# Start-up order of the decoder step: prompt loads and row statistics ahead of the first adaptive-norm block, with the small parameter loads on the scalar queue

A Trainium2 kernel in Tile, reviewed for correctness before it was run.

## The reference

~~~python
import jax, jax.numpy as jnp
from jax import lax
import numpy as np
D_MODEL = 2048
BATCH = 1
SEQ = 1024
DEPTH = 1
DEC_BATCH = 8
DEC_SEQ = 1
PAST_LEN = 8192
PAGE_SIZE = 128
D_MIX = D_MODEL
D_ML = D_MIX // 2
D_CM = D_MIX - D_ML
ML_HEADS = 4
ML_HD = D_ML // ML_HEADS
CM_GROUPS = 4
CM_GD = D_CM // CM_GROUPS
CM_CHUNK = 128
ML_CHUNK = 128
D_IN = 5 * D_ML + 2 * ML_HEADS + 3 * D_CM
EPS = 1e-6
kernel_name = 'hymba_mlstm_chunkmlp_decoder_step'
def rmsnorm(x, g):
    xf = x.astype(jnp.float32)
    y = xf * lax.rsqrt(jnp.mean(xf * xf, axis=-1, keepdims=True) + EPS)
    return (y * g.astype(jnp.float32)).astype(x.dtype)
def layernorm(x, g):
    xf = x.astype(jnp.float32)
    mu = jnp.mean(xf, axis=-1, keepdims=True)
    xc = xf - mu
    y = xc * lax.rsqrt(jnp.mean(xc * xc, axis=-1, keepdims=True) + EPS)
    return (y * g.astype(jnp.float32)).astype(x.dtype)
def mlstm_chunk(carry, inp):
    C, n, m = carry
    q, k, v, ig, lf = inp
    L = q.shape[2]
    b = jnp.cumsum(lf, axis=-1)
    causal = jnp.tril(jnp.ones((L, L), dtype=bool))
    D = jnp.where(causal, b[..., :, None] - b[..., None, :] + ig[..., None, :], -jnp.inf)
    a = b + m[..., None]
    mt = jnp.maximum(a, jnp.max(D, axis=-1))
    w_intra = jnp.exp(D - mt[..., None])
    w_inter = jnp.exp(a - mt)
    s = jnp.einsum('bhtd,bhsd->bhts', q, k) * w_intra
    num = w_inter[..., None] * jnp.einsum('bhvd,bhtd->bhtv', C, q) + jnp.einsum('bhts,bhsv->bhtv', s, v)
    den = w_inter * jnp.einsum('bhd,bhtd->bht', n, q) + jnp.sum(s, axis=-1)
    h = num / jnp.maximum(jnp.abs(den), jnp.exp(-mt))[..., None]
    m_new = mt[..., -1]
    g_end = jnp.exp(b[..., -1:] - b + ig - m_new[..., None])
    decay = jnp.exp(a[..., -1] - m_new)
    C_new = decay[..., None, None] * C + jnp.einsum('bhs,bhsv,bhsd->bhvd', g_end, v, k)
    n_new = decay[..., None] * n + jnp.einsum('bhs,bhsd->bhd', g_end, k)
    return (C_new, n_new, m_new), h
def mlstm(q, k, v, ig, lf, C0, n0, m0):
    B, T, H, d = q.shape
    L = min(ML_CHUNK, T)
    nc = T // L
    c4 = lambda t: t.reshape(B, nc, L, H, t.shape[-1]).transpose(1, 0, 3, 2, 4)
    c3 = lambda t: t.reshape(B, nc, L, H).transpose(1, 0, 3, 2)
    (C1, n1, m1), hs = lax.scan(mlstm_chunk, (C0, n0, m0), (c4(q), c4(k), c4(v), c3(ig), c3(lf)))
    h = hs.transpose(1, 0, 3, 2, 4).reshape(B, T, H, hs.shape[-1])
    return h, C1, n1, m1
def spatial_mix(v, w_s, b_s):
    B, T, G, dg = v.shape
    L = min(CM_CHUNK, T)
    nc = T // L
    w = jnp.where(jnp.tril(jnp.ones((L, L), dtype=bool)), w_s[:, :L, :L], 0)
    vc = v.reshape(B, nc, L, G, dg)
    out = jnp.einsum('gts,bcsgd->bctgd', w, vc) + b_s[:, :L].T[None, None, :, :, None]
    return out.reshape(B, T, G, dg)
def mixer_layer(x, c, C0, n0, m0, g_norm, w_ada, b_ada, w_in, b_igate, b_fgate, g_mh, g_cmv, w_s, b_s, w_out):
    B, T, _ = x.shape
    f32 = jnp.float32
    shift, scale, gate = jnp.split(jax.nn.silu(c) @ w_ada + b_ada, 3, axis=-1)
    h = rmsnorm(x, g_norm) * (1 + scale[:, None, :]) + shift[:, None, :]
    p = h @ w_in
    sizes = [D_ML] * 5 + [ML_HEADS] * 2 + [D_CM] * 3
    offs = [int(o) for o in np.cumsum(sizes)[:-1]]
    q, k, v, o, z_ml, i_pre, f_pre, u, v_cm, z_cm = jnp.split(p, offs, axis=-1)
    heads = lambda t: t.reshape(B, T, ML_HEADS, ML_HD)
    ig = (i_pre + b_igate).astype(f32)
    lf = jax.nn.log_sigmoid((f_pre + b_fgate).astype(f32))
    h_ml, C1, n1, m1 = mlstm(heads(q).astype(f32), heads(k).astype(f32) * (ML_HD ** -0.5),
                             heads(v).astype(f32), ig, lf,
                             C0.astype(f32), n0.astype(f32), m0.astype(f32))
    h_ml = jax.nn.sigmoid(heads(o)) * h_ml.astype(x.dtype)
    h_ml = rmsnorm(h_ml, g_mh.reshape(ML_HEADS, ML_HD)).reshape(B, T, D_ML) * jax.nn.silu(z_ml)
    u = jax.nn.gelu(u)
    v_n = layernorm(jax.nn.gelu(v_cm).reshape(B, T, CM_GROUPS, CM_GD), g_cmv.reshape(CM_GROUPS, CM_GD))
    h_cm = u * spatial_mix(v_n, w_s, b_s).reshape(B, T, D_CM) * jax.nn.silu(z_cm)
    out = jnp.concatenate([h_ml, h_cm], axis=-1) @ w_out
    x = x + gate[:, None, :] * out
    return x, C1, n1, m1, v_n.reshape(B, T, D_CM)
def setup_inputs(seed: int = 0) -> dict:
    key = jax.random.key(seed)
    ks = jax.random.split(key, 24)
    nrm = jax.random.normal
    f32 = jnp.float32
    b_f = jnp.linspace(3.0, 6.0, ML_HEADS, dtype=f32)[None, :] + 0.1 * nrm(ks[12], (DEPTH, ML_HEADS), f32)
    return {
        'x_prompt': nrm(ks[0], (BATCH, SEQ, D_MODEL), f32),
        'x_sample': nrm(ks[1], (DEC_BATCH, DEC_SEQ, D_MODEL), f32),
        'state_C': 0.02 * nrm(ks[2], (DEPTH, DEC_BATCH, ML_HEADS, ML_HD, ML_HD), f32),
        'state_n': 0.02 * nrm(ks[3], (DEPTH, DEC_BATCH, ML_HEADS, ML_HD), f32),
        'state_m': jax.random.uniform(ks[4], (DEPTH, DEC_BATCH, ML_HEADS), f32, 0.0, 2.0),
        'c_prompt': nrm(ks[5], (BATCH, D_MODEL), f32),
        'c_sample': nrm(ks[6], (DEC_BATCH, D_MODEL), f32),
        'g_norm': 1.0 + 0.02 * nrm(ks[7], (DEPTH, D_MODEL), f32),
        'w_ada': 0.5 * D_MODEL ** -0.5 * nrm(ks[8], (DEPTH, D_MODEL, 3 * D_MODEL), f32),
        'b_ada': 0.02 * nrm(ks[9], (DEPTH, 3 * D_MODEL), f32),
        'w_in': D_MODEL ** -0.5 * nrm(ks[10], (DEPTH, D_MODEL, D_IN), f32),
        'b_igate': 0.1 * nrm(ks[11], (DEPTH, ML_HEADS), f32),
        'b_fgate': b_f,
        'g_mh': 1.0 + 0.02 * nrm(ks[13], (DEPTH, D_ML), f32),
        'g_cmv': 1.0 + 0.02 * nrm(ks[14], (DEPTH, D_CM), f32),
        'w_s': CM_CHUNK ** -0.5 * nrm(ks[15], (DEPTH, CM_GROUPS, CM_CHUNK, CM_CHUNK), f32),
        'b_s': 1.0 + 0.1 * nrm(ks[16], (DEPTH, CM_GROUPS, CM_CHUNK), f32),
        'w_out': D_MIX ** -0.5 * nrm(ks[17], (DEPTH, D_MIX, D_MODEL), f32),
        'g_final': 1.0 + 0.02 * nrm(ks[18], (D_MODEL,), f32),
    }
def reference(x_prompt, x_sample, state_C, state_n, state_m, c_prompt, c_sample,
              g_norm, w_ada, b_ada, w_in, b_igate, b_fgate, g_mh, g_cmv, w_s, b_s, w_out, g_final):
    f32 = jnp.float32
    zC = jnp.zeros((BATCH, ML_HEADS, ML_HD, ML_HD), f32)
    zn = jnp.zeros((BATCH, ML_HEADS, ML_HD), f32)
    zm = jnp.zeros((BATCH, ML_HEADS), f32)
    yp, ys = x_prompt, x_sample
    Cp_l, np_l, mp_l, Cs_l, ns_l, ms_l, vs_l = [], [], [], [], [], [], []
    for l in range(DEPTH):
        lp = (g_norm[l], w_ada[l], b_ada[l], w_in[l], b_igate[l], b_fgate[l],
              g_mh[l], g_cmv[l], w_s[l], b_s[l], w_out[l])
        yp, Cp, np_, mp, _ = mixer_layer(yp, c_prompt, zC, zn, zm, *lp)
        ys, Cs, ns, ms, vs = mixer_layer(ys, c_sample, state_C[l], state_n[l], state_m[l], *lp)
        Cp_l.append(Cp); np_l.append(np_); mp_l.append(mp)
        Cs_l.append(Cs); ns_l.append(ns); ms_l.append(ms); vs_l.append(vs)
    y_prompt = rmsnorm(yp, g_final)
    y_sample = rmsnorm(ys, g_final)
    return (y_prompt, y_sample,
            jnp.stack(Cp_l), jnp.stack(np_l), jnp.stack(mp_l),
            jnp.stack(Cs_l), jnp.stack(ns_l), jnp.stack(ms_l), jnp.stack(vs_l))
_drawn_inputs = setup_inputs
def setup_inputs(seed=0):
    import zlib
    import numpy as np
    out = dict(_drawn_inputs(seed))
    spreads = {}
    factors = {'g_mh': 8.0, 'g_cmv': 2.78, 'b_s': 5.746, 'g_final': 2.823}
    for name, (base, spread) in spreads.items():
        noise = np.random.default_rng([zlib.crc32(name.encode()), seed]).standard_normal(out[name].shape)
        drawn = base * np.exp(spread * noise) if base else spread * noise
        out[name] = __import__('jax').numpy.asarray(drawn.astype(out[name].dtype))
    for name, factor in factors.items():
        out[name] = (out[name] * factor).astype(out[name].dtype)
    return out
~~~

## The kernel before

This version passed the check below.

Parts that the change does not touch are left out, as marked.

~~~python
from contextlib import ExitStack
import concourse.bass as bass
import concourse.tile as tile
from concourse import mybir
from concourse.masks import make_identity
from concourse._compat import with_exitstack
F32 = mybir.dt.float32
F32R = mybir.dt.float32r
AF = mybir.ActivationFunctionType
ALU = mybir.AluOpType
AX = mybir.AxisListType
P = 128
DM = 2048
SEQ = 1024
HALF = 512
NB = 8
NH = 4
HD = 256
KT = DM // P
EPS = 1e-6
GC = 0.044715
GS = 0.7978845608028654
BIG = 1.0e30
SEC = {"q": 0, "k": 1024, "v": 2048, "o": 3072, "z": 4096, "u": 5128, "vc": 6152, "zc": 7176}
SPLIT = ["v0", "v1", "v2", "v3", "o0", "o1", "o2", "o3", "vc0", "vc1", "vc2", "vc3", "k0", "q0"]
@with_exitstack
def tile_decoder_step(
    ctx: ExitStack,
    tc: tile.TileContext,
    x_prompt, x_sample, state_C, state_n, state_m, c_prompt, c_sample,
    g_norm, w_ada, b_ada, w_in, b_igate, b_fgate, g_mh, g_cmv, w_s, b_s, w_out, g_final,
    y_prompt, y_sample, nC_p, nn_p, nm_p, nC_s, nn_s, nm_s, nv_s,
):
    nc = tc.nc
    V, A, G, T, S = nc.vector, nc.scalar, nc.gpsimd, nc.tensor, nc.sync
    cp = ctx.enter_context(tc.tile_pool(name="cp", bufs=1))
    hp = ctx.enter_context(tc.tile_pool(name="hp", bufs=KT))
    wp = ctx.enter_context(tc.tile_pool(name="wp", bufs=3))
    gp = ctx.enter_context(tc.tile_pool(name="gp", bufs=15))
    rp = ctx.enter_context(tc.tile_pool(name="rp", bufs=7))
    sp = ctx.enter_context(tc.tile_pool(name="sp", bufs=2))
    dr = ctx.enter_context(tc.tile_pool(name="dr", bufs=1, space=bass.MemoryType.DRAM))
    pp = ctx.enter_context(tc.tile_pool(name="pp", bufs=8, space=bass.MemoryType.PSUM))
    late = tc.keep_in_program_order
    held = [False]
    def pin(ins):
        return late(ins) if held[0] else ins
    uid = [0]
    def nm(s):
        uid[0] += 1
        return f"{s}{uid[0]}"
    def g2(shape, dt=F32):
        return gp.tile(shape, dt, tag="g2", name=nm("g2_"))
    def r1(shape):
        return rp.tile(shape, F32, tag="r1", name=nm("r1_"))
    def sr(shape):
        return rp.tile(shape, F32, tag="sr", name=nm("sr"), bufs=4)
    def sm(shape):
        n = 1
        for d in shape[1:]:
            n *= d
        return sp.tile(shape, F32, tag=f"s{n}", name=nm("s_"), bufs=2 if n >= 32 else 8)
    def psb():
        return pp.tile([P, 512], F32, tag="pp", name=nm("pp_"))
    wada = w_ada[0].rearrange("(k p) f -> p k f", p=P)
    win = w_in[0].rearrange("(k p) f -> p k f", p=P)
    wout = w_out[0].rearrange("(k p) f -> p k f", p=P)
    xp = x_prompt[0].rearrange("(t p) d -> p t d", p=P)
    yp = y_prompt[0].rearrange("(t p) d -> p t d", p=P)
    ident = cp.tile([P, P], F32, tag="ident", name="ident")
    make_identity(nc, ident)
    cs = r1([P, P])
    S.dma_start(cs, c_sample.rearrange("b (k p) -> (b k) p", p=P))
    cc_ = r1([KT, P])
    S.dma_start(cc_, c_prompt.rearrange("b (k p) -> (b k) p", p=P))
    xall = cp.tile([P, 4, DM], F32, tag="yacc", name="x_a")
    prow = r1([P, P])
    G.memset(prow, 0.0)
    bgate = cp.tile([P, 2, 4], F32, tag="bgate", name="bgate")
    S.dma_start(prow[0:48, :], b_ada.rearrange("o (k p) -> (o k) p", p=P))
    S.dma_start(prow[48:64, :], g_norm.rearrange("o (k p) -> (o k) p", p=P))
    S.dma_start(prow[64:72, :], g_mh.rearrange("o (k p) -> (o k) p", p=P))
    S.dma_start(prow[72:80, :], g_cmv.rearrange("o (k p) -> (o k) p", p=P))
    wg = cp.tile([P, KT, 32], F32, tag="wg", name="wg")
    G.memset(wg, 0.0)
    xsb = []
    sgs = r1([P, P])
    A.activation(sgs, cs, AF.Sigmoid)
    V.tensor_tensor(out=cs, in0=cs, in1=sgs, op=ALU.mult)
    sgp = r1([KT, P])
    A.activation(sgp, cc_, AF.Sigmoid)
    V.tensor_tensor(out=cc_, in0=cc_, in1=sgp, op=ALU.mult)
    scT = cp.tile([P, KT, 32], F32, tag="scT", name="scT")
    G.memset(scT, 0.0)
    pt = psb()
    T.transpose(pt[:, 0:P], cs, ident)
    T.transpose(pt[:, P:P + KT], cc_, ident[0:KT, 0:KT])
    V.tensor_copy(scT[:, :, 0:NB], pt[:, 0:P].rearrange("p (b k) -> p k b", b=NB))
    V.tensor_copy(scT[:, :, NB], pt[:, P:P + KT])
    sel9 = cp.tile([P, 16], F32, tag="sel9", name="sel9")
    V.tensor_tensor(out=sel9, in0=ident[:, 0:16], in1=ident[:, 32:48], op=ALU.add)
    V.tensor_tensor(out=sel9, in0=sel9, in1=ident[:, 64:80], op=ALU.add)
    V.tensor_tensor(out=sel9, in0=sel9, in1=ident[:, 96:112], op=ALU.add)
    maskT = cp.tile([P, P], F32, tag="maskT", name="maskT")
    G.memset(maskT, 0.0)
    G.affine_select(out=maskT, in_=maskT, pattern=[[1, P]], compare_op=ALU.is_ge, fill=-BIG, base=0, channel_multiplier=-1)
    mhalf = cp.tile([P, 4], F32, tag="mhalf", name="mhalf")
    G.memset(mhalf, -0.5)
    pfm = cp.tile([P, 80], F32, tag="pfm", name="pfm")
    pt = psb()
    T.transpose(pt[:, 0:P], prow, ident)
    V.tensor_copy(pfm, pt[:, 0:80])
    bada1 = cp.tile([P, KT], F32, tag="bada1", name="bada1")
    V.tensor_scalar(out=bada1, in0=pfm[:, 16:32], scalar1=1.0, scalar2=None, op0=ALU.add)
    gmh = pfm[:, 64:72]
    gcmv = pfm[:, 72:80]
    def rstd_of(ssq, n, mul, w):
        r = sm([P, w])
        G.tensor_scalar(out=r, in0=ssq, scalar1=mul, scalar2=EPS, op0=ALU.mult, op1=ALU.add)
        G.tensor_tensor(out=r, in0=r, in1=mhalf[:, 0:w], op=ALU.pow)
        return r
    shf = cp.tile([P, KT, 9], F32, tag="shf", name="shf")
    scl = cp.tile([P, KT, 9], F32, tag="scl", name="scl")
    gate_d = dr.tile([16, DM], F32, name="gate_d")
    def ada_pair(blk):
        ps = psb()
        raws = []
        for hf in range(2):
            for kq in range(8):
                raw = wp.tile([P, 2, 256], F32, tag="gt", name=nm("gt"), bufs=4) if kq % 4 == 3 else g2([P, 2, 256])
                c0 = (1 - hf) * DM + blk * 256
                late(S.dma_start(raw, wada[:, 2 * kq:2 * kq + 2, c0:c0 + 256]))
                raws.append(raw)
        for hf in range(2):
            for kq in range(8):
                raw = raws.pop(0)
                for g in range(2):
                    j = (2 * kq + g) % 4
                    pin(T.matmul(ps[32 * j:32 * j + 32, hf * 256:hf * 256 + 256], scT[:, 2 * kq + g, :], raw[:, g, :],
                                 start=(kq < 2), stop=(kq >= 6), tile_position=(0, 32 * j)))
            if hf == 0:
                yield
        ab = g2([P, 512])
        V.tensor_copy(ab, ps)
        yield
        pf = psb()
        for i in range(4):
            pin(T.matmul(pf[:, 16 * i:16 * i + 16], ab[:, P * i:P * i + P], sel9, start=True, stop=True))
        pv = pf[:, 0:64].rearrange("p (k r) -> p k r", r=16)[:, :, 0:9]
        kb = slice(2 * blk, 2 * blk + 2)
        bc = lambda t: t.unsqueeze(2).broadcast_to([P, 2, 9])
        V.tensor_tensor(out=scl[:, kb, :], in0=pv[:, 0:2, :], in1=bc(bada1[:, kb]), op=ALU.add)
        V.tensor_tensor(out=scl[:, kb, :], in0=scl[:, kb, :], in1=bc(pfm[:, 48 + 2 * blk:50 + 2 * blk]), op=ALU.mult)
        V.tensor_tensor(out=shf[:, kb, :], in0=pv[:, 2:4, :], in1=bc(pfm[:, kb]), op=ALU.add)
        yield
    def ada_gate(n):
        ps = psb()
        for hf in range(2):
            for kq in range(4):
                raw = wp.tile([P, 4, 256], F32, tag="raw", name=nm("raw"), bufs=3)
                c0 = 2 * DM + n * 512 + hf * 256
                S.dma_start(raw, wada[:, 4 * kq:4 * kq + 4, c0:c0 + 256])
                for g in range(4):
# ... lines 164 to 170 left out
        bb = wp.tile([16, 512], F32, tag="gt", name=nm("gt"), bufs=4)
        late(S.dma_start(bb, b_ada[0:1, 2 * DM + n * 512:2 * DM + n * 512 + 512].partition_broadcast(16)))
        V.tensor_tensor(out=bb, in0=pf[0:16, :], in1=bb, op=ALU.add)
        G.dma_start(gate_d[:, n * 512:n * 512 + 512], bb)
        yield
    hs = cp.tile([P, KT, 32], F32, tag="hs", name="hs")
    G.memset(hs, 0.0)
    def sample_norm():
        part = sm([NB, 4])
        for n in range(4):
            tr = g2([NB, 512])
            A.activation(tr, xsb[n // 2][:, (n % 2) * 512:(n % 2) * 512 + 512], AF.Square, accum_out=part[:, n:n + 1])
        ssq, r = sm([NB, 1]), sm([NB, 1])
        V.tensor_reduce(out=ssq, in_=part, axis=AX.X, op=ALU.add)
        G.tensor_scalar(out=r, in0=ssq, scalar1=1.0 / DM, scalar2=EPS, op0=ALU.mult, op1=ALU.add)
        G.tensor_tensor(out=r, in0=r, in1=mhalf[0:NB, 0:1], op=ALU.pow)
        for n in range(2):
            V.tensor_scalar(out=xsb[n], in0=xsb[n], scalar1=r, scalar2=None, op0=ALU.mult)
    def sample_T():
        pt = psb()
        for kt in range(KT):
            T.transpose(pt[:, kt * NB:kt * NB + NB], xsb[kt // 8][:, (kt % 8) * P:(kt % 8) * P + P], ident[0:NB, 0:NB])
        V.tensor_copy(hs[:, :, 0:NB], pt[:, 0:KT * NB].rearrange("p (k b) -> p k b", b=NB))
    def sample_h():
# ... lines 195 to 206 left out
    def prep_block(blk, xt, half):
        hfs = []
        for i in range(2):
# ... lines 210 to 215 left out
            hi_ = hp.tile([P, HALF + NB], F32R, tag="hhi", name=nm("hhi"))
# ... lines 217 to 221 left out
            lo_ = hp.tile([P, HALF + NB], F32R, tag="hlo", name=nm("hlo"))
            lo = lo_[:, 0:HALF]
            (V if half == 0 else G).tensor_tensor(out=lo, in0=hf, in1=hi.bitcast(F32), op=ALU.subtract)
            hhi[kt], hlo[kt] = hi_, lo_
            hfs.append(hf)
        return hfs
    def gates_mm(blk, hfs):
        if blk == 0:
            gacc[0] = psb()
        for g in range(2):
            kt = 2 * blk + g
            j = kt % 4
            T.matmul(gacc[0][32 * j:32 * j + 32, :], wg[:, kt, :], hfs[g], start=(kt < 4), stop=(kt >= 12), tile_position=(0, 32 * j))
    def gates_block(blk, hfs):
        pg = psb()
        for g in range(4):
            pin(T.matmul(pg[32 * g:32 * g + 32, :], wg[:, 2 * blk + g, :], hfs[g], start=True, stop=True, tile_position=(0, 32 * g)))
        if blk == 0:
            gacc[0] = g2([P, 512])
# ... lines 241 to 243 left out
    psd = dr.tile([P, len(SPLIT) * 256], F32, name="psd")
    psa = dr.tile([NB, len(SPLIT), 256], F32, name="psa")
    psf = dr.tile([18 * 2 * NB, P], F32, name="psf")
# ... lines 247 to 253 left out
    def collect(key, h, aps):
        n = len(order) % 8
        order.append(key + str(h))
        if n == 0:
            fm_[0] = sp.tile([P, 8, 2, NB], F32, tag="fm", name=nm("fm"), bufs=1)
# ... lines 259 to 268 left out
    def wsplit(raw, a, n, over_h=False):
        if over_h:
            hi, lo = (hp.tile([P, HALF + NB], F32R, tag=t, name=nm(t))[:, 0:a * n].rearrange("p (a n) -> p a n", a=a) for t in ("hhi", "hlo"))
        else:
            hi, lo = (wp.tile([P, a, n], F32R, tag=t, name=nm(t), bufs=4) for t in ("whi", "wlo"))
# ... lines 274 to 292 left out
    def load(d):
        raw = wp.tile([P, 4, 256], F32, tag="raw", name=nm("raw"), bufs=3)
        if d[0] == "s":
            key, h, kq, _ = d[1:]
            c0 = SEC[key] + h * 256
            S.dma_start(raw, win[:, 4 * kq:4 * kq + 4, c0:c0 + 256])
            return raw
        k0, n, gated, _ = d[1:]
# ... lines 301 to 330 left out
    def early_piece(key, blk, eng=G):
        raw = wp.tile([P, 2, 256], F32, tag="raw", name=nm("raw"), bufs=3)
        late(eng.dma_start(raw, win[:, 2 * blk:2 * blk + 2, SEC[key]:SEC[key] + 256]))
        return raw
    def section(key, h, token_major, samples, parts=None):
# ... lines 336 to 395 left out
    def sample_only(key, h):
        c0 = SEC[key] + h * 256
        acc = psb()
        for kq in range(4):
            raw = wp.tile([P, 4, 256], F32, tag="raw", name=nm("raw"), bufs=3)
            S.dma_start(raw, win[:, 4 * kq:4 * kq + 4, c0:c0 + 256])
            sample_mm(acc, raw, kq)
            yield
        sample_out(acc, key, h)
        yield
    CT = [cp.tile([P, 2, HD + 1], F32, tag=f"CT{h}", name=f"CT{h}") for h in range(NH)]
    mlast = cp.tile([4, 1], F32, tag="mlast", name="mlast")
# ... lines 408 to 423 left out
    def gates(half):
# ... lines 425 to 433 left out
        V.tensor_tensor(out=pre, in0=pg[:, 0:32].rearrange("p (c g h) -> p c g h", c=4, g=2),
                        in1=bgate.unsqueeze(1).broadcast_to([P, 4, 2, 4]), op=ALU.add)
        row = g2([P, 4, 64])
        G.memset(row, 0.0)
# ... lines 438 to 454 left out
        Q = g2([P, HALF])
# ... lines 456 to 480 left out
    def w_intra(h, gt):
# ... lines 482 to 484 left out
        Pm = gp.tile([P, 512], F32, tag="g2", name=nm("Pm"))
# ... lines 486 to 490 left out
    def ml_k(pt):
        k = []
        for ft in range(2):
            t = g2([P, 512])
            for o, tk in pt[ft]:
                A.activation(t[:, tk], o, AF.Copy, scale=HD ** -0.5)
            k.append(t)
        kt = []
        for pr in range(2):
# ... lines 500 to 505 left out
            V.tensor_copy(t, pk)
            kt.append(t)
        return k, kt
    def ml_q(pt):
        q = []
        for ft in range(2):
            t = g2([P, 512])
            for o, tk in pt[ft]:
                V.tensor_copy(t[:, tk], o)
            q.append(t)
        return q
    def ml_v(pt):
        v = []
        for j in range(2):
            t = g2([P, 2, HD + 1])
            G.memset(t[:, :, HD:HD + 1], 1.0)
            A.copy(t[:, :, 0:HD], pt[j].rearrange("p (a d) -> p a d", a=2))
            v.append(t)
        return v
    def ml_o(pt):
        o = []
        for j in range(2):
            t = g2([P, 512])
            A.activation(t, pt[j], AF.Sigmoid)
            o.append(t)
        return o
    def ml_z(pt, h):
        z = []
        for ft in range(2):
            t = g2([P, 512])
            for o, tk in pt[ft]:
                A.activation(t[:, tk], o, AF.Sigmoid)
                V.scalar_tensor_tensor(out=t[:, tk], in0=o, scalar=gmh[:, 2 * h + ft:2 * h + ft + 1], in1=t[:, tk], op0=ALU.mult, op1=ALU.mult)
            z.append(t)
        return z
    def ml_chain(half, h, k, ktok, v, q, Pm, gt):
# ... lines 542 to 575 left out
    def ml_post(h, num, o, z, gt):
# ... lines 577 to 583 left out
        for c in range(4):
            nv = num[c // 2][:, c % 2, 0:HD]
            V.scalar_tensor_tensor(out=nv, in0=nv, scalar=rd[:, c:c + 1], in1=o[c // 2][:, (c % 2) * 256:(c % 2) * 256 + 256], op0=ALU.mult, op1=ALU.mult)
            tr = r1([P, HD])
            A.activation(tr, nv, AF.Square, accum_out=ssq[:, c:c + 1])
        rs = rstd_of(ssq, 4, 1.0 / HD, 4)
        for c in range(4):
# ... lines 591 to 593 left out
        for vt in range(2):
# ... lines 595 to 597 left out
            V.tensor_tensor(out=z[vt], in0=z[vt], in1=ph, op=ALU.mult)
            hc.append(split(z[vt]))
        return hc
    def split(f):
# ... lines 602 to 606 left out
    wsT = cp.tile([P, NH, P], F32, tag="wsT", name="wsT")
    bsb = cp.tile([P, NH, P], F32, tag="bsb", name="bsb")
    wsr = []
    def cm_load():
        for g in range(NH):
            t = r1([P, P])
            late(S.dma_start(t, w_s[0, g]))
            wsr.append(t)
            late(S.dma_start(bsb[:, g, :], b_s[0, g:g + 1, :].partition_broadcast(P)))
    def cm_consts():
        pw = psb()
# ... lines 618 to 621 left out
    def gelu2(ps, t, hold=lambda i: i):
        if not isinstance(ps, list):
            ps = [(ps, slice(0, t.shape[-1]))]
        for o, tk in ps:
            hold(A.activation(t[:, tk], o, AF.Square))
        V.tensor_scalar(out=t, in0=t, scalar1=GC, scalar2=1.0, op0=ALU.mult, op1=ALU.add)
        for o, tk in ps:
# ... lines 629 to 632 left out
    def cm_v(pt):
        y = []
        mv = sm([P, 4, 2])
        for j in range(2):
            t = g2([P, 512])
            gelu2(pt[j], t)
            for a in range(2):
                st = sm([P, 6])
                V.bn_stats(out=st, in_=t[:, a * 256:a * 256 + 256])
                V.bn_aggr(out=mv[:, 2 * j + a, :], in_=st)
            y.append(t)
        rs = sm([P, 4])
        G.tensor_scalar(out=rs, in0=mv[:, :, 1], scalar1=0.25, scalar2=EPS, op0=ALU.mult, op1=ALU.add)
# ... lines 646 to 653 left out
    def cm_mix(g, y):
        m = []
        for dt in range(2):
# ... lines 657 to 662 left out
            G.tensor_tensor(out=t3, in0=t3, in1=bsb[:, g, :].unsqueeze(1).broadcast_to([P, 4, P]), op=ALU.add)
            m.append(t)
        return m
    def cm_u(pt, m):
# ... lines 667 to 670 left out
    def cm_z(pt, m):
        hc = []
        for dt in range(2):
# ... lines 674 to 677 left out
            V.tensor_tensor(out=m[dt], in0=m[dt], in1=t, op=ALU.mult)
            hc.append(split(m[dt]))
        return hc
    gfin = g_final.rearrange("(o d) -> o d", o=1)
    def gbc(src, n):
        t = wp.tile([P, 512], F32, tag="gt", name=nm("gt"), bufs=4)
        S.dma_start(t, src[:, n * 512:n * 512 + 512].partition_broadcast(P))
        return t
    def wo_mm(hc, sp_, tt, po=None, more=False):
# ... lines 687 to 706 left out
    def fold_x(ya, half, part=None):
        for n in range(4):
            gt = gbc(gate_d[8:9, :], n) if part is not None else last_gate(n)
            for pr in range(2):
                xl = wp.tile([P, 2, 512], F32, tag="xl", name=nm("xl"), bufs=2)
                S.dma_start(xl, xp[:, 4 * half + 2 * pr:4 * half + 2 * pr + 2, n * 512:n * 512 + 512])
                for t2 in range(2):
                    tt = 2 * pr + t2
                    yv = ya[:, tt, n * 512:n * 512 + 512]
                    late(V.tensor_tensor(out=yv, in0=yv, in1=gt, op=ALU.mult))
                    G.tensor_tensor(out=yv, in0=yv, in1=xl[:, t2, :], op=ALU.add)
                    if part is not None:
                        A.activation(xl[:, t2, :], yv, AF.Square, accum_out=part[:, tt, n:n + 1])
                yield
    def finish(ya, half):
        part = sm([P, 4, 4])
        yield from fold_x(ya, half, part)
        ssq = sm([P, 4])
        V.tensor_reduce(out=ssq, in_=part, axis=AX.X, op=ALU.add)
        rs = rstd_of(ssq, 4, 1.0 / DM, 4)
        yield
        for n in range(4):
# ... lines 729 to 735 left out
    def out_proj_last(ya, k0, hc, half, rest, head):
        part = sm([P, 4, 4])
        def add(tt, n, po):
            yv = ya[:, tt, n * 512:n * 512 + 512]
            V.tensor_tensor(out=yv, in0=yv, in1=po, op=ALU.add)
            tr = g2([P, 512])
            A.activation(tr, yv, AF.Square, accum_out=part[:, tt, n:n + 1])
        gf = []
        for n in range(2):
            t = wp.tile([P, 2, 512], F32, tag="xl", name=nm("xl"), bufs=2)
            S.dma_start(t.rearrange("p a c -> p (a c)"), gfin[:, n * 1024:n * 1024 + 1024].partition_broadcast(P))
            gf += [t[:, 0, :], t[:, 1, :]]
        po3 = [wo_mm(rest, head[1], tt, more=True) for tt in range(4)]
# ... lines 749 to 751 left out
        def scale_out(tt, cut):
            ssq = sm([P, 1])
            late(V.tensor_reduce(out=ssq, in_=part[:, tt, :], axis=AX.X, op=ALU.add))
            rs = rstd_of(ssq, 1, 1.0 / DM, 1)
            w_ = 1024 // cut
            for c in range(cut):
# ... lines 758 to 765 left out
        for it in order:
            if it is None:
                sps.append(take("w", k0, 3, True, half)[1])
                continue
            tt, n = it
# ... lines 771 to 781 left out
    gs_d = dr.tile([NB, 8], F32, name="gs_d")
    gv_d = dr.tile([32, HD], F32, name="gv_d")
    cq_d = dr.tile([32, HD], F32, name="cq_d")
    wi_d = dr.tile([1, 32], F32, name="wi_d")
    hc_d = dr.tile([NB, DM], F32, name="hc_d")
    NR = 32
    def s_gates():
        ps = psb()
        for kq in range(4):
            for g in range(4):
                T.matmul(ps[32 * g:32 * g + 32, 0:8], hs[:, 4 * kq + g, :], wg[:, 4 * kq + g, 0:8],
                         start=(kq == 0), stop=(kq == 3), tile_position=(0, 32 * g))
        e = sm([P, 8])
# ... lines 795 to 800 left out
        sg = cp.tile([NR, 8], F32, tag="sg", name="sg")
        sb = cp.tile([NR, 2], F32, tag="sb", name="sb")
        yield
        for h in range(NH):
# ... lines 805 to 807 left out
            late(S.dma_start(sg[r, 2:3], state_m[0, :, h:h + 1]))
            late(S.dma_start(sb[r, 0:1], b_igate[0:1, h:h + 1].partition_broadcast(8)))
            late(S.dma_start(sb[r, 1:2], b_fgate[0:1, h:h + 1].partition_broadcast(8)))
        gst["s"] = (sg, sb)
        yield
    def s_gate_math(sg, sb):
        so = cp.tile([NR, 4], F32, tag="so", name="so")
        t = cp.tile([NR, 6], F32, tag="st", name="st")
# ... lines 816 to 826 left out
        decb = cp.tile([P, NR], F32, tag="decb", name="decb")
        G.dma_start(decb, wi_d.partition_broadcast(P))
        return so, decb
    def s_sum():
# ... lines 831 to 833 left out
        for g in range(4):
            t = r1([NB * n, 256])
            late(S.dma_start(t, v[g, 0:NB * n, :]))
            ts_.append(t)
        yield
        late(V.tensor_tensor(out=ts_[0], in0=ts_[0], in1=ts_[1], op=ALU.add))
# ... lines 840 to 851 left out
    def s_bc(src):
        t = r1([NR, HD])
        for h in range(NH):
            late(S.dma_start(t[8 * h:8 * h + 8, :], src[0:1, h * HD:h * HD + HD].partition_broadcast(8)))
        return t
    def s_silu(z):
# ... lines 858 to 860 left out
    def s_cm():
        vc, u, z = s_row("vc"), s_row("u"), s_row("zc")
        gb = s_bc(g_cmv)
        wb = cp.tile([NR, 2], F32, tag="swb", name="swb")
        for h in range(NH):
            late(S.dma_start(wb[8 * h:8 * h + 8, 0:1], w_s[0, h, 0:1, 0:1].partition_broadcast(8)))
            late(S.dma_start(wb[8 * h:8 * h + 8, 1:2], b_s[0, h:h + 1, 0:1].partition_broadcast(8)))
        yield
        yield
# ... lines 870 to 893 left out
    def s_ml1(so):
# ... lines 895 to 900 left out
        d = cp.tile([NR, 4], F32, tag="sden", name="sden")
        t = r1([NR, HD])
        V.scalar_tensor_tensor(out=t, in0=q, scalar=1.0, in1=k, op0=ALU.mult, op1=ALU.mult, accum_out=d[:, 0:1])
        t = r1([NR, HD])
        V.scalar_tensor_tensor(out=t, in0=q, scalar=1.0, in1=n0, op0=ALU.mult, op1=ALU.mult, accum_out=d[:, 1:2])
        V.tensor_tensor(out=d[:, 0:1], in0=d[:, 0:1], in1=so[:, 2:3], op=ALU.mult)
        V.scalar_tensor_tensor(out=d[:, 1:2], in0=d[:, 1:2], scalar=so[:, 1:2], in1=d[:, 0:1], op0=ALU.mult, op1=ALU.add)
# ... lines 908 to 923 left out
        gvT = cp.tile([P, 64], F32, tag="gvT", name="gvT")
        V.tensor_copy(gvT, pt[:, 0:64])
        V.tensor_scalar(out=v, in0=v, scalar1=d[:, 0:1], scalar2=None, op0=ALU.mult)
        cq = cp.tile([P, 64], F32, tag="cq", name="cq")
        sv.update(d=d, v=v, gvT=gvT, cq=cq)
    def s_state(b, hp_, decb):
        Ct = wp.tile([P, 4, HD], F32, tag="xl", name=nm("xl"), bufs=2)
        late(S.dma_start(Ct, state_C[0, b, 2 * hp_:2 * hp_ + 2].rearrange("h (a p) d -> p (h a) d", p=P)))
        qb, kb = g2([P, 512]), g2([P, 512])
        for t, key in ((qb, "q"), (kb, "k")):
            for hh in range(2):
                src = sample_row(key, 2 * hp_ + hh)[b:b + 1]
                dst = t[:, hh * HD:hh * HD + HD]
                late(S.dma_start(dst if len(src.shape) == 2 else dst.rearrange("p (f c) -> p f c", f=2), src.partition_broadcast(P)))
        yield
        for n in range(4):
            col = ((2 * hp_ + n // 2) * NB + b) * 2 + n % 2
            t = r1([P, HD])
            late(V.scalar_tensor_tensor(out=t, in0=Ct[:, n, :], scalar=1.0, in1=qb[:, n // 2 * HD:n // 2 * HD + HD], op0=ALU.mult, op1=ALU.mult,
                                        accum_out=sv["cq"][:, col:col + 1]))
        yield
        for hh in range(2):
# ... lines 946 to 954 left out
    def s_ml2(so):
# ... lines 956 to 964 left out
        o, z = s_row("o"), s_row("z")
        gb = s_bc(g_mh)
        yield
        yield
# ... lines 969 to 972 left out
        ssq = sm([NR, 1])
        A.activation(t, num, AF.Square, accum_out=ssq)
        rs = sm([NR, 1])
        G.tensor_scalar(out=rs, in0=ssq, scalar1=1.0 / HD, scalar2=EPS, op0=ALU.mult, op1=ALU.add)
# ... lines 977 to 982 left out
    def s_out():
        ts_ = []
        for n in range(4):
            t = g2([NB, 512])
            late(S.dma_start(t, hc_d[:, n * 512:n * 512 + 512]))
            ts_.append(t)
        yield
        yield
# ... lines 991 to 995 left out
        V.tensor_copy(hs[:, :, 0:NB], pt[:, 0:KT * NB].rearrange("p (k b) -> p k b", b=NB))
        part = sm([NB, 4])
        ys = []
        for n in range(4):
            ps = psb()
            for hf in range(2):
                for kq in range(4):
                    raw = wp.tile([P, 4, 256], F32, tag="raw", name=nm("raw"), bufs=3)
                    c0 = n * 512 + hf * 256
                    S.dma_start(raw, wout[:, 4 * kq:4 * kq + 4, c0:c0 + 256])
                    for g in range(4):
                        T.matmul(ps[32 * g:32 * g + 32, hf * 256:hf * 256 + 256], hs[:, 4 * kq + g, :], raw[:, g, :],
                                 start=(kq == 0), stop=(kq == 3), tile_position=(0, 32 * g))
                    yield
            e = g2([P, 512])
            A.copy(e, ps)
            xl = wp.tile([NB, 512], F32, tag="xl", name=nm("xl"), bufs=2)
            late(S.dma_start(xl, x_sample[:, 0, n * 512:n * 512 + 512]))
            gt = wp.tile([NB, 512], F32, tag="gt", name=nm("gt"), bufs=4)
            late(S.dma_start(gt, gate_d[0:NB, n * 512:n * 512 + 512]))
            yield
            p2 = psb()
            late(T.matmul(p2[0:16, :], sel9, e, start=True, stop=True))
            y = g2([NB, 512])
            V.tensor_tensor(out=y, in0=p2[0:NB, :], in1=gt, op=ALU.mult)
            V.tensor_tensor(out=y, in0=y, in1=xl, op=ALU.add)
            t = g2([NB, 512])
            A.activation(t, y, AF.Square, accum_out=part[:, n:n + 1])
            ys.append(y)
        ssq, rs = sm([NB, 1]), sm([NB, 1])
        V.tensor_reduce(out=ssq, in_=part, axis=AX.X, op=ALU.add)
        G.tensor_scalar(out=rs, in0=ssq, scalar1=1.0 / DM, scalar2=EPS, op0=ALU.mult, op1=ALU.add)
        G.tensor_tensor(out=rs, in0=rs, in1=mhalf[0:NB, 0:1], op=ALU.pow)
        for n in range(4):
            gt = wp.tile([NB, 512], F32, tag="gt", name=nm("gt"), bufs=4)
            late(S.dma_start(gt, gfin[:, n * 512:n * 512 + 512].partition_broadcast(NB)))
            yield
            V.scalar_tensor_tensor(out=ys[n], in0=ys[n], scalar=rs, in1=gt, op0=ALU.mult, op1=ALU.mult)
            G.dma_start(y_sample[:, 0, n * 512:n * 512 + 512], ys[n])
    def rstd_rows(part):
        ssq = sm([P, 4])
        V.tensor_reduce(out=ssq, in_=part, axis=AX.X, op=ALU.add)
        r = cp.tile([P, 4], F32, tag="rstdx", name=nm("rstdx"))
        G.tensor_scalar(out=r, in0=ssq, scalar1=1.0 / DM, scalar2=EPS, op0=ALU.mult, op1=ALU.add)
        G.tensor_tensor(out=r, in0=r, in1=mhalf, op=ALU.pow)
        return r
    rstdB = [None]
    def back_a():
        yield from s_gates()
        for key in ("k", "v", "q"):
            yield from sample_only(key, 0)
        for n in range(4):
            yield from ada_gate(n)
        part = sm([P, 4, 4])
        for tt in range(4):
            for n in range(2):
                xl = wp.tile([P, 1024], F32, tag="xl", name=nm("xl"), bufs=2)
                late(S.dma_start(xl, xp[:, 4 + tt, n * 1024:n * 1024 + 1024]))
                yield
                for i in range(2):
                    late(A.activation(xl[:, i * 512:i * 512 + 512], xl[:, i * 512:i * 512 + 512], AF.Square, accum_out=part[:, tt, 2 * n + i:2 * n + i + 1]))
        rstdB[0] = rstd_rows(part)
        yield
    def back_b():
        so, decb = s_gate_math(*gst["s"])
        yield
        yield from s_sum()
        yield from s_ml1(so)
        yield from s_cm()
        g0 = iter(())
        for b in range(NB):
            for hp_ in range(2):
                g1 = s_state(b, hp_, decb)
                for _ in range(2):
                    next(g0, None)
                    next(g1)
                    yield
                g0 = g1
        for _ in g0:
            yield
        yield from s_ml2(so)
        yield from s_out()
    pieces = [[wsplit(early_piece(key, 0), 2, 256)] for key in "kvq"]
    held[0] = True
    ada = ada_pair(0)
    for _ in ada:
        pass
    for tt in range(4):
        late(S.dma_start(xall[:, tt, :], xp[:, tt, :]))
    raws = [early_piece(key, 1, S) for key in "kvq"]
    S.dma_start(wg[:, :, 0:8], win[:, :, 5120:5128])
    for n in range(2):
        xsb.append(wp.tile([NB, 1024], F32, tag="xl", name=nm("xl"), bufs=2))
        S.dma_start(xsb[n], x_sample[:, 0, n * 1024:n * 1024 + 1024])
    S.dma_start(bgate[:, 0, :], b_igate.partition_broadcast(P))
    S.dma_start(bgate[:, 1, :], b_fgate.partition_broadcast(P))
    part = sm([P, 4, 4])
    for tt in range(4):
        for n in range(4):
            tr = psb()
            xv = xall[:, tt, n * 512:n * 512 + 512]
            if n % 2 == 0:
                A.activation(tr, xv, AF.Square, accum_out=part[:, tt, n:n + 1])
            else:
                V.scalar_tensor_tensor(out=tr, in0=xv, scalar=1.0, in1=xv, op0=ALU.mult, op1=ALU.mult, accum_out=part[:, tt, n:n + 1])
    rstdA = rstd_rows(part)
    sample_norm()
    first = [section(key, 0, key == "v", False, pieces[i]) for i, key in enumerate("kvq")]
    got = [None] * 3
    def step(i):
        got[i] = next(first[i])
    stream.extend(plan())
    for blk in range(9):
        if blk > 1:
            for i, raw in enumerate(raws):
                pieces[i].append(wsplit(raw, 2, 256))
            if blk == 8:
                break
            raws = [early_piece(key, blk) for key in "kvq"]
        held[0] = True
        if blk:
            ada = ada_pair(blk)
            next(ada)
        xt = lambda tt: xall[:, tt, blk * 256:blk * 256 + 256]
        for tt in range(4):
            V.tensor_scalar(out=xt(tt), in0=xt(tt), scalar1=rstdA[:, tt:tt + 1], scalar2=None, op0=ALU.mult)
        if blk:
            step(0)
            next(ada)
            step(1)
            next(ada)
        hfs = (hfs if blk % 2 else []) + prep_block(blk, xt, 0)
        if blk:
            step(2)
        if blk % 2:
            gates_block(blk - 1, hfs)
        held[0] = False
        if blk == 1:
            sample_T()
    cm_load()
    for i in range(3):
        step(i)
    class Prep:
        def __init__(self):
            self.x, self.hf = {}, {}
        def load(self, blk):
            xl = wp.tile([P, 4, 256], F32, tag="xl", name=nm("xl"), bufs=2)
            S.dma_start(xl, xp[:, 4:8, blk * 256:blk * 256 + 256])
            for tt in range(4):
                V.tensor_scalar(out=xl[:, tt, :], in0=xl[:, tt, :], scalar1=rstdB[0][:, tt:tt + 1], scalar2=None, op0=ALU.mult)
            self.x[blk] = xl
        def block(self, blk):
            self.hf[blk] = prep_block(blk, lambda tt: self.x[blk][:, tt, :], 1)
            if blk:
                gates_mm(blk - 1, self.hf[blk - 1])
    pend = None
    for half in range(2):
        ya = cp.tile([P, 4, DM], F32, tag="yacc", name=f"yacc{half}")
        for j in range(NH):
            if half == 0 and j == 0:
                k, ktok = ml_k(got[0])
                v = ml_v(got[1])
                q = ml_q(got[2])
                sample_h()
                cm_consts()
                def front():
                    yield from gates(0)
                    gst["Pm"] = w_intra(0, gst["gt"])
                    yield
                bgq[0] = front()
                o = ml_o(run("o", j, True, half))
                z = ml_z(run("z", j, False, half), j)
                for _ in bgq[0]:
                    pass
                gt, Pm = gst["gt"], gst["Pm"]
                bgq[0] = back_a()
                num = ml_chain(half, j, k, ktok, v, q, Pm, gt)
                hc = []
                y = cm_v(run("vc", j, True, half, lambda: hc.extend(ml_post(0, num, o, z, gt))))
            else:
                k, ktok = ml_k(run("k", j, False, half))
                if pend is not None:
# ... lines 1178 to 1191 left out
            if j == 3:
                for _ in bgq[0]:
                    pass
                if half:
                    bgq[0] = fold_x(ya, half)
# ... lines 1197 to 1228 left out
            else:
# ... lines 1230 to 1233 left out
                for _ in bgq[0]:
                    pass
                out_proj_last(ya, 8 + 2 * j, hc, half, hml, head)
_INS = ['x_prompt', 'x_sample', 'state_C', 'state_n', 'state_m', 'c_prompt', 'c_sample', 'g_norm', 'w_ada', 'b_ada',
        'w_in', 'b_igate', 'b_fgate', 'g_mh', 'g_cmv', 'w_s', 'b_s', 'w_out', 'g_final']
_OUTS = [((1, 1024, 2048), 'float32'), ((8, 1, 2048), 'float32'), ((1, 1, 4, 256, 256), 'float32'), ((1, 1, 4, 256), 'float32'),
         ((1, 1, 4), 'float32'), ((1, 8, 4, 256, 256), 'float32'), ((1, 8, 4, 256), 'float32'), ((1, 8, 4), 'float32'),
         ((1, 8, 1, 1024), 'float32')]
def kernel(**inputs):
# ... lines 1243 to 1249 left out
    for name in _INS:
        a = _np.ascontiguousarray(inputs[name])
        arrays[f"in_{name}_dram"] = a
        args.append(nc.dram_tensor(f"in_{name}_dram", a.shape, _mybir.dt.from_np(a.dtype), kind="ExternalInput").ap())
    for i, (shape, dtype) in enumerate(_OUTS):
        dt = _mybir.dt.from_np(_np.dtype(dtype))
        args.append(nc.dram_tensor(f"out_{i}_dram", shape, dt, kind="ExternalOutput").ap())
# ... lines 1257 to 1261 left out
~~~

## The change

The first half of the prompt is loaded at the very start of the sync queue, so that its mean-square statistics run while the first adaptive-norm weights are still arriving. The small conditioning and parameter loads move to the scalar engine's DMA queue so that they do not wait behind the prompt. The statistics are issued before `ada_pair(0)` and kept in program order. The gate-weight, sample and gate-bias loads stay behind the first weight blocks, now in a fixed order.

~~~diff
--- before.py
+++ after.py
@@ -68,20 +68,22 @@
     xp = x_prompt[0].rearrange("(t p) d -> p t d", p=P)
     yp = y_prompt[0].rearrange("(t p) d -> p t d", p=P)
     ident = cp.tile([P, P], F32, tag="ident", name="ident")
     make_identity(nc, ident)
+    xall = cp.tile([P, 4, DM], F32, tag="yacc", name="x_a")
+    for tt in range(4):
+        late(S.dma_start(xall[:, tt, :], xp[:, tt, :]))
     cs = r1([P, P])
-    S.dma_start(cs, c_sample.rearrange("b (k p) -> (b k) p", p=P))
+    A.dma_start(cs, c_sample.rearrange("b (k p) -> (b k) p", p=P))
     cc_ = r1([KT, P])
-    S.dma_start(cc_, c_prompt.rearrange("b (k p) -> (b k) p", p=P))
-    xall = cp.tile([P, 4, DM], F32, tag="yacc", name="x_a")
+    A.dma_start(cc_, c_prompt.rearrange("b (k p) -> (b k) p", p=P))
     prow = r1([P, P])
     G.memset(prow, 0.0)
     bgate = cp.tile([P, 2, 4], F32, tag="bgate", name="bgate")
-    S.dma_start(prow[0:48, :], b_ada.rearrange("o (k p) -> (o k) p", p=P))
-    S.dma_start(prow[48:64, :], g_norm.rearrange("o (k p) -> (o k) p", p=P))
-    S.dma_start(prow[64:72, :], g_mh.rearrange("o (k p) -> (o k) p", p=P))
-    S.dma_start(prow[72:80, :], g_cmv.rearrange("o (k p) -> (o k) p", p=P))
+    A.dma_start(prow[0:48, :], b_ada.rearrange("o (k p) -> (o k) p", p=P))
+    A.dma_start(prow[48:64, :], g_norm.rearrange("o (k p) -> (o k) p", p=P))
+    A.dma_start(prow[64:72, :], g_mh.rearrange("o (k p) -> (o k) p", p=P))
+    A.dma_start(prow[72:80, :], g_cmv.rearrange("o (k p) -> (o k) p", p=P))
     wg = cp.tile([P, KT, 32], F32, tag="wg", name="wg")
     G.memset(wg, 0.0)
     xsb = []
     sgs = r1([P, P])
@@ -1076,30 +1078,28 @@
         yield from s_ml2(so)
         yield from s_out()
     pieces = [[wsplit(early_piece(key, 0), 2, 256)] for key in "kvq"]
     held[0] = True
-    ada = ada_pair(0)
-    for _ in ada:
-        pass
-    for tt in range(4):
-        late(S.dma_start(xall[:, tt, :], xp[:, tt, :]))
-    raws = [early_piece(key, 1, S) for key in "kvq"]
-    S.dma_start(wg[:, :, 0:8], win[:, :, 5120:5128])
-    for n in range(2):
-        xsb.append(wp.tile([NB, 1024], F32, tag="xl", name=nm("xl"), bufs=2))
-        S.dma_start(xsb[n], x_sample[:, 0, n * 1024:n * 1024 + 1024])
-    S.dma_start(bgate[:, 0, :], b_igate.partition_broadcast(P))
-    S.dma_start(bgate[:, 1, :], b_fgate.partition_broadcast(P))
     part = sm([P, 4, 4])
     for tt in range(4):
         for n in range(4):
             tr = psb()
             xv = xall[:, tt, n * 512:n * 512 + 512]
             if n % 2 == 0:
-                A.activation(tr, xv, AF.Square, accum_out=part[:, tt, n:n + 1])
+                late(A.activation(tr, xv, AF.Square, accum_out=part[:, tt, n:n + 1]))
             else:
-                V.scalar_tensor_tensor(out=tr, in0=xv, scalar=1.0, in1=xv, op0=ALU.mult, op1=ALU.mult, accum_out=part[:, tt, n:n + 1])
+                late(V.scalar_tensor_tensor(out=tr, in0=xv, scalar=1.0, in1=xv, op0=ALU.mult, op1=ALU.mult, accum_out=part[:, tt, n:n + 1]))
     rstdA = rstd_rows(part)
+    ada = ada_pair(0)
+    for _ in ada:
+        pass
+    raws = [early_piece(key, 1, S) for key in "kvq"]
+    late(S.dma_start(wg[:, :, 0:8], win[:, :, 5120:5128]))
+    for n in range(2):
+        xsb.append(wp.tile([NB, 1024], F32, tag="xl", name=nm("xl"), bufs=2))
+        late(S.dma_start(xsb[n], x_sample[:, 0, n * 1024:n * 1024 + 1024]))
+    late(S.dma_start(bgate[:, 0, :], b_igate.partition_broadcast(P)))
+    late(S.dma_start(bgate[:, 1, :], b_fgate.partition_broadcast(P)))
     sample_norm()
     first = [section(key, 0, key == "v", False, pieces[i]) for i, key in enumerate("kvq")]
     got = [None] * 3
     def step(i):
~~~

## The check

The check is the build for the chip, then a run in the instruction-level simulator with its race detector on. The run must end, and the outputs must be finite and agree with the reference within bounds. The ways it can end:

A. it passes
B. a data race: two accesses to the same memory (SBUF, PSUM or DRAM) that nothing orders, a PSUM bank conflict among them
C. a semaphore race: a wait that different increments can meet, or an increment or clear that is not ordered with a wait and can change what the wait sees
D. deadlock or hang: instructions wait on each other for ever, whether the build finds the cycle, the simulator stops, or the run times out
E. NaN or inf turns up in an output or on the way
F. wrong values: finite, but they differ from the reference by more than the check allows
G. a read of memory that was never written or still holds another tile's data, or an access out of bounds
H. the build refuses the kernel: no space, an operand or instruction that the hardware rules do not allow, or a check of the builder such as low-precision accumulation
I. the chip stops the program with an error

## The review, before the run

**Names and order in Python.** `late` and `xp` are bound before the new loop over `xall`. `raws`, `xsb` and `rstdA` are all still assigned before the `blk` loop that uses them. No expression changed its operands; only positions, queues and pins differ.

**PSUM slots, the place that deserves the least trust.**
- The `pp` tag has 8 slots. Its first writes used to run: two `pt`, ada `ps` and `pf`, sixteen `tr`. Now they run: two `pt`, sixteen `tr`, then `ps` and `pf`.
- Every accessor of a `pt` or `tr` comes before `ada_pair(0)` in code. `tr` is only a dump for the square and nobody reads it, so each slot frees after one write.
- The pinned matmuls into `ps` now wait, through slot order, for the statistics. Those wait only for `xall`, which is first among the pinned loads on S. No path leads back from `xall` to the matmuls.

**Other pools, counted.**
- `g2` (15): `ada_pair(0)` takes 12 raws and one `ab`. `sample_norm` then adds four, 17 in all, so two must wait for raws. Those raws are consumed by ada matmuls that come earlier in code. The sequence is the same as before.
- `gt` (4): exactly four from `ada_pair(0)`, as before.
- `raw` (3): the three block-0 pieces are consumed by `wsplit` before `early_piece(key, 1, S)` asks for slots.
- `xl` (2): the two `xsb` tiles come first, unchanged.
- `r1` (7): `cs, cc_, prow, sgs, sgp`, in the same order.
- `s16`, `s4` and `rstdx`: `rstd_rows` still precedes `sample_norm`.
- `yacc` (1): `x_a` is still the first holder and `yacc0` comes much later.

Walking the code in order, no new allocation needs a slot whose last user comes later. Pins only add edges from earlier to later code, so they cannot close a cycle where, as here, no slot waits for later code.

**Pinned S queue.** The order is `xall` ×4, sixteen ada raws, three block-1 raws, `wg`, two `xsb`, two `bgate`, then `ada_pair(1)`. The block-1 raws wait for `wsplit` of pieces loaded by G, which depends on nothing behind them on S. `ada_pair(1)` needs `g2` slots from `sample_norm`, whose `xsb` loads sit ahead on the same queue. `wg` waits for its `G.memset` and arrives before `gates_block(0, hfs)`.

**Loads moved to A.** The Trainium skill's "DMA: Bandwidth & Descriptors" allows plain copies from SP or ACT, both on the hardware descriptor path. There is no cast or accumulation here, and shapes are unchanged. `prow` is zeroed by `G.memset` and then four DMAs write disjoint rows 0–79. The overlap with the memset is a tracked write-after-write. Rows 80–127 stay zero, so the transpose reads nothing unwritten. The sigmoids and the pinned squares on A wait for DMA completion in scheduled order; the `cs` and `cc_` loads precede their readers.

**Races.** `xall` is written by DMA, read by the squares, then scaled in place by `V.tensor_scalar(out=xt(tt), ...)`. That is read-after-write, then write-after-read, on one tracked tile. A and V write disjoint columns of `part`, and `rstd_rows` reads them all afterwards. A and V write different `tr` tiles, each a full bank. "PSUM — Partial Sum Buffer" forbids two engines in one bank and quadrant at once, and slot release separates successive users. DMA completion semaphores are generated, and a second hardware-DMA issuer is ordinary use.

**Operand rules.** Both inputs of the pinned `scalar_tensor_tensor` are the same `xv`, so they start in the same quadrant. PSUM outputs are fp32. Pinning an instruction with `accum_out` already happens in `s_state` and `back_a`.

**Numerics.** Every value is computed from the same operands with the same instruction, so outputs should match the passing version.

The remaining doubt is a build-time slot or pin conflict in lines not shown, such as the body of `wsplit`.

Chances: A 91%, B 1%, C 1%, D 4%, E 0.5%, F 0.5%, G 0.5%, H 1%, I 0.5%.

Forecast: A

## The result

The version passed the check. It also gave the right result on a Trainium2 chip.

## Which parts matter

Each of these was run through the same check:

- the change without its part at lines 80 to 83 (from `S.dma_start(prow[0:48, :], b_ada.rearrange("o (k p) -> (o k) p", p=P))`) of the kernel before: passed the check
- the change without its part at lines 1080 to 1091 (from `ada = ada_pair(0)`) of the kernel before: passed the check
- the change without its part at lines 1098 to 1102 (from `A.activation(tr, xv, AF.Square, accum_out=part[:, tt, n:n + 1])`) of the kernel before: was refused by the build ("IndexError: list index out of range /   line 1248, in kernel: tile_decoder_step(tc, *args) /   line 1092, in tile_decoder_step: sample_norm()")

## Why

The change moves work and alters no operand. The points to check are whether every producer still precedes its consumers and whether any slot waits on later work.

**Prompt tile and statistics.** `late(S.dma_start(xall[:, tt, :], xp[:, tt, :]))` now stands near the top. The squares read `xv` later in code, and `V.tensor_scalar(out=xt(tt), in0=xt(tt), scalar1=rstdA[:, tt:tt + 1], ...)` overwrites it later still. That scaling also needs `rstdA`, so it follows the statistics by data as well as by the tracked write-after-read. Dropping the old load without adding the new one would have left `xall` unwritten (not run).

**PSUM.** The tag `pp` has eight slots. After the two `pt`, the sixteen `tr` now come before `ps` and `pf` of `ada_pair(0)`. Each `tr` is written once and never read, so its slot depends on nothing later. The pinned matmuls may wait for the statistics. The statistics wait for `xall`, whose four loads precede the adaptive-norm loads on the sync queue, and for earlier users of the `pp` slots, which all come earlier in code.

**Pinned loads.** `wg`, `xsb` and `bgate` are newly pinned, after the block-1 pieces and ahead of `ada_pair(1)`. `sample_norm()` follows the `xsb` loads in code. The body of `keep_in_program_order` is not printed. If it orders work as named, its edges run from earlier to later code and cannot alone make a loop.

**Parameter rows.** `G.memset(prow, 0.0)` still precedes the four row loads, which fill disjoint rows 0 to 79. With the loads ahead of the memset, the zeros would wipe them (not run). The same holds for `wg`.

**What the runs decide.**
- Leaving out the part at lines 80 to 83 keeps the `prow` loads on sync, and that passed. The check does not need that queue change.
- Leaving out the part at 1080 to 1091 keeps the old block while the new one is added. `ada_pair(0)` then runs twice, before and after the statistics, and `xall` is loaded again. It passed. `xsb` grows to four entries, but both copies of the loop write `xsb[n]` for n of 0 and 1. Entries 2 and 3 are never written in the code shown, so by that reading they take no slot in the two-slot `xl` tag.
- Leaving out the part at 1098 to 1102 removes the old block and never adds the new one. `xsb` stays empty and `sample_norm()` stops with "IndexError: list index out of range". The removal and the re-insertion are one move.

**Not settled.** No run removes only the new pins, or only the early `xall` load, or only the move of `cs` and `cc_` to the scalar queue. The third run stopped in Python, so it says nothing about scheduling. The lines left out, such as the body of `wsplit`, are covered only by the runs.

## On a chip

The result states that this version also gave the right result on a Trainium2 chip, so correctness there is shown for that run. Whether the early statistics save time is shown by nothing; the Trainium skill's "DMA: Bandwidth & Descriptors" says that all issuing queues share the same 16 DMA engines, so moving loads to the scalar queue adds no DMA bandwidth.

## The review in hindsight

The forecast was right. The deciding step was the PSUM count: "Now they run: two `pt`, sixteen `tr`, then `ps` and `pf`", followed by the observation that "Those wait only for `xall`, which is first among the pinned loads on S." That addressed a new dependency the reorder creates, from the pinned matmuls back through the statistics; its "only" leaves out the earlier users of the `pp` slots, which also come earlier in code.

The walk of the pinned sync queue was also useful, because it placed the `xsb` loads ahead of `ada_pair(1)` and so ahead of the work that competes for `g2` slots.

One step rests on less than its wording suggests. "Pins only add edges from earlier to later code, so they cannot close a cycle" takes the meaning of `keep_in_program_order` from its name, since its body is not printed. The pass agrees with that reading but does not prove it.

## What to carry to other kernels

When a block is moved past another, list what it produces, Python lists included, and check that each consumer still follows it; here the removal without the re-insertion left `xsb` empty and the build stopped. Then recount the first-write order of each shared tag and ask whether any slot now waits for work that comes later in code. A run with one part left out may keep both copies of a moved block, so work out what it really executed before drawing a conclusion from its pass.
